# A change to a kernel

A Trainium2 kernel in Tile. Each change is traced through the code before it is run; then its result is given, and at the end why.

## The inputs

From the reference program:

~~~python
D_MODEL = 1024
BATCH = 1
SEQ = 256
DEPTH = 2
CHUNK = 64
EPS = 1e-6
ROPE_BASE = 10000.0
RET_HEADS = 4
RET_DIM = 128
RET_VDIM = 128
ATT_HEADS = 8
ATT_DIM = 64
ATT_LEFT_CHUNKS = 8
REL_CLIP = 128
REL_SIZE = CHUNK - 1 + REL_CLIP + 1
SB_HEADS = 16
SB_DIM = 64
SB_BLOCK = 128
N_EXPERTS = 16
N_GROUPS = 4
TOP_K = 2
D_EXPERT = 512
N_EVEN = (DEPTH + 1) // 2
N_ODD = DEPTH // 2
RET_W = RET_HEADS * RET_DIM
RET_VW = RET_HEADS * RET_VDIM
ATT_W = ATT_HEADS * ATT_DIM
EVEN_IN = 2 * RET_W + 2 * RET_VW + 3 * ATT_W
EVEN_MIX = RET_VW + ATT_W
EVEN_SPLITS = (RET_W, 2 * RET_W, 2 * RET_W + RET_VW, 2 * RET_W + 2 * RET_VW,
               2 * RET_W + 2 * RET_VW + ATT_W, 2 * RET_W + 2 * RET_VW + 2 * ATT_W)
SB_W = SB_HEADS * SB_DIM
ODD_IN = 3 * SB_W
HEAD_DIM = 64
ROPE_DIM = HEAD_DIM // 4
ROPE_THETA = 500000.0
Q_BLOCK = 128
FOX_HEADS = D_MODEL // (2 * HEAD_DIM)
NSA_HEADS = D_MODEL // (2 * HEAD_DIM)
NSA_KV_GROUPS = 2
NSA_HPG = NSA_HEADS // NSA_KV_GROUPS
def setup_inputs(seed=0):
    out = dict(first_inputs(seed))
    for name, value in second_inputs(seed + 1).items():
        if name != "x":
            out[name + "_2"] = value
    return out
def setup_inputs(seed=0):
    import zlib
    import numpy as np
    out = dict(_drawn_inputs(seed))
    spreads = {}
    factors = {'att_q_norm_g': 8.0,
     'att_k_norm_g': 3.837,
     'ev_cmp_pos_k_2': 29.431,
     'ev_cmp_pos_v_2': 4.089,
     'od_lambda_2': 8.0,
     'od_subln_g_2': 64.0,
     'att_rel_bias': 3.241}
    for name, (base, spread) in spreads.items():
        noise = np.random.default_rng([zlib.crc32(name.encode()), seed]).standard_normal(out[name].shape)
        drawn = base * np.exp(spread * noise) if base else spread * noise
        out[name] = __import__('jax').numpy.asarray(drawn.astype(out[name].dtype))
    for name, factor in factors.items():
        out[name] = (out[name] * factor).astype(out[name].dtype)
    return out
~~~

## The kernel

This version passes the check below. Parts that the changes do not touch are left out, as marked.

~~~python
import math
from collections import deque
from contextlib import ExitStack, contextmanager
import numpy as np
import concourse.bass as bass
import concourse.tile as tile
from concourse import mybir
from concourse._compat import with_exitstack
F32 = mybir.dt.float32
F32R = mybir.dt.float32r
BF16 = mybir.dt.bfloat16
I32 = mybir.dt.int32
# ... lines 13 to 15 left out
PSUM = bass.MemoryType.PSUM
DRAM = bass.MemoryType.DRAM
P = 128
D = 1024
S = 256
# ... lines 21 to 29 stand in the diff
MID = 1
NE = 16
DE = 512
DFF = 2816
_INS = [
    "x", "c", "ada_w", "ada_b", "norm1_g", "norm2_g", "even_w_in", "even_w_out", "att_q_norm_g",
    "att_k_norm_g", "att_rel_bias", "odd_w_in", "odd_w_out", "router_w", "router_b", "exp_w_gate",
    "exp_w_up", "exp_w_down", "mem_2", "positions_2", "sandwich_g_2", "mem_norm_g_2", "ev_w_in_2",
# ... lines 38 to 42 left out
def _pack(parts):
    offs, cols, n = {}, [], 0
    for name, a in parts:
        a = np.asarray(a, np.float32)
        full = np.zeros((P, a.shape[1]), np.float32)
        full[: a.shape[0]] = a
        offs[name] = (n, a.shape[0], a.shape[1])
        cols.append(full)
        n += a.shape[1]
    return np.ascontiguousarray(np.concatenate(cols, axis=1)), offs
def shape_constants():
# ... lines 54 to 67 left out
        ("before", np.tile(np.concatenate([np.arange(4)[None, :] > np.arange(4)[:, None],
                                           np.arange(4)[None, :] < np.arange(4)[:, None]], axis=1).reshape(1, 32), (P, 1))),
# ... lines 70 to 94 left out
    hot = (np.arange(192)[:, None] == idx[None, :]).astype(np.float32)
    first, fo = _pack([
# ... lines 97 to 101 left out
    return {"keep": keep, "masks": masks, "first": first, "hot": np.ascontiguousarray(hot)}, ko, fo
class Net:
    def __init__(self, ctx, tc, I, C, ko, fo):
# ... lines 105 to 109 left out
        self.ring = en(tc.tile_pool(name="ring", bufs=RING))
        self.hl = en(tc.tile_pool(name="hl", bufs=HL))
        self.sp = en(tc.tile_pool(name="sp", bufs=2))
        self.htp = en(tc.tile_pool(name="ht", bufs=1))
        self.turn, self.nload = [self.ring] * RING, 0
# ... lines 115 to 120 left out
    def phase(self, name, ring=0, shared=False):
        tc = self.tc
        with ExitStack() as es:
            private = es.enter_context(tc.tile_pool(name=name, bufs=1, reuse_waits="tile"))
            if ring:
                extra = es.enter_context(tc.tile_pool(name=name + "_ring", bufs=ring, reuse_waits="tile"))
                self.turn = [self.ring] * RING + [extra] * ring + ([self.hl] * HL + [self.htp] if shared else [])
            self.nload = 0
            yield private
            self.turn, self.nload = [self.ring] * RING, 0
# ... lines 131 to 135 left out
    def bank(self, shape, name="bk", dt=F32):
        t = self.ps.tile([P, 512], dt, tag="bk", name=name)
        n = int(np.prod(shape[1:]))
        v = t[:, :n]
        if len(shape) == 3:
            v = v.rearrange("p (a b) -> p a b", a=shape[1])
        elif len(shape) == 4:
            v = v.rearrange("p (a b c) -> p a b c", a=shape[1], b=shape[2])
        return v[: shape[0]]
    def tr(self, out, in_):
        n = in_.shape[0]
        self.nc.tensor.transpose(out, in_, self.k("ident")[:n, :n])
    def copy(self, out, in_):
        self.flip ^= 1
        if self.flip:
            self.nc.scalar.copy(out, in_)
        else:
            self.nc.vector.tensor_copy(out, in_)
    def split(self, src, hi, lo):
        self.nc.scalar.copy(hi, src)
        self.nc.vector.tensor_tensor(lo, src, hi.bitcast(F32), op=ALU.subtract)
    def load(self, src):
        k, n = src.shape[0] // P, src.shape[1]
        pool = self.turn[self.nload % len(self.turn)]
        self.nload += 1
        raw = pool.tile([P, k, n], F32, tag="hTlo" if pool is self.htp else "w", name="w")
        self.nc.sync.dma_start(raw, src.rearrange("(k p) n -> p k n", p=P))
        return raw
    def wsplit(self, src):
        pin = self.tc.keep_in_program_order
        a, b = src.shape[1:]
        w = self.hl.tile([P, 2, a, b], F32R, tag="w", name="hl")
        pin(self.nc.scalar.copy(w[:, 0], src))
        pin(self.nc.vector.tensor_tensor(w[:, 1], src, w[:, 0].bitcast(F32), op=ALU.subtract))
# ... lines 170 to 174 left out
    def plan_rows(self, W):
        nk, n = W.shape[0] // P, W.shape[1]
        kr, ku = self.cut_rows(nk, n)
        for k in range(0, nk, ku):
            k1 = k // kr * kr
            self.stream.append((W, (W.tensor.name, W.offset, k1), W[P * k1:P * (k1 + kr), :], (slice(None), slice(k - k1, k - k1 + ku))))
    def plan_cols(self, W):
        for b in range(W.shape[1] // P):
            c0 = 256 * (b // 2)
            self.stream.append((W, (W.tensor.name, W.offset, c0), W[:, c0:c0 + 256],
                                (slice(None), slice(None), slice(128 * (b % 2), 128 * (b % 2) + 128))))
    def plan_out(self, W, order=None):
        nk = W.shape[0] // P
        kr = min(nk, 4)
        for k1 in (order or range(0, nk, 2))[::kr // 2]:
            for c in range(2):
                for k0 in range(0, kr, 2):
                    self.stream.append((W, (W.tensor.name, W.offset, k1, c), W[P * k1:P * (k1 + kr), 512 * c:512 * c + 512],
                                        (slice(None), slice(k0, k0 + 2))))
    def plan_ffn(self, l):
        def raw(w, f):
            W, c0 = self.I[w][l], 256 * (f // 2)
            src = W[c0:c0 + 256, :] if w == "ffn_wd_2" else W[:, c0:c0 + 256]
            b = f % 2
            sl = (slice(None), slice(b, b + 1)) if w == "ffn_wd_2" else \
                (slice(None), slice(None), slice(128 * b, 128 * b + 128))
            self.stream.append((W, (w, l, c0), src, sl))
        for f in range(DFF // P + 1):
            if f < DFF // P:
                raw("ffn_wg_2", f)
                raw("ffn_wu_2", f)
            if f:
                raw("ffn_wd_2", f - 1)
# ... lines 208 to 249 left out
    def split_ahead(self, n):
        if self.hold:
            n = 1 if n > AHEAD else PRE
        while len(self.split_units) < n and self.stream and self.stream[0] is not None \
                and (self.live < HL or not self.split_units):
            W, key, src, sl = self.stream.popleft()
            if key not in self.raws:
                self.raws[key] = self.load(src)
            self.split_units.append((W, self.wsplit(self.raws[key][sl])))
            self.live += 1
    def prefetch(self, n):
        for e in list(self.stream)[:n]:
            if e is None:
                return
            W, key, src, sl = e
            if key not in self.raws:
                self.raws[key] = self.load(src)
    def unit(self, W):
        self.split_ahead(1 + AHEAD)
        w, u = self.split_units.popleft()
        assert w.offset == W.offset and w.tensor is W.tensor
# ... lines 271 to 274 left out
    def resume(self):
        if self.stream and self.stream[0] is None:
# ... lines 277 to 284 left out
        mm = self.nc.tensor.matmul
        mm(out, lh, rh, start=start, stop=False)
        mm(out, lh, rl, start=False, stop=False)
        mm(out, ll, rh, start=False, stop=stop)
# ... lines 289 to 294 left out
    def tick(self):
# ... lines 296 to 299 left out
        for w in list(self.light):
            w[1] += w[2]
            while w[1] >= 1 and w in self.light:
                self.step(w)
    def step(self, w):
        w[1] -= 1
        if next(w[0], self) is self:
# ... lines 307 to 312 left out
    def fill(self, n):
        self.owed += n
        while self.owed >= 1 and self.todo:
            if next(self.todo[0], self) is self:
# ... lines 317 to 329 left out
    def settle(self):
        while self.light:
            self.step(self.light[0])
        self.flush()
    def pipe(self, n, steps, fills):
        for i in range(n + len(steps) - 1):
            for s, step in enumerate(steps):
                if 0 <= i - s < n:
                    step(i - s)
                    self.fill(fills(i) if callable(fills) else fills)
    def lin_rows(self, hT, W, evac):
        hi, lo = hT
        nk, n = W.shape[0] // P, W.shape[1]
        ku = self.cut_rows(nk, n)[1]
        units = []
        for t in range(2):
            ps = self.bank([P, n], name="lin")
            for k0 in range(0, nk, ku):
# ... lines 348 to 350 left out
                for k in range(k0, k0 + ku):
                    sl = (slice(None), k, slice(128 * t, 128 * t + 128))
                    self.mm3(ps, (hi[sl], lo[sl]), (wh[:, k - k0, :], wl[:, k - k0, :]), k == 0, k == nk - 1)
# ... lines 354 to 358 left out
    def lin_cols(self, hT, W, evac):
        hi, lo = hT
        for b in range(W.shape[1] // P):
            wh, wl = self.unit(W)
            ps = self.bank([P, 256], name="linc")
            for k0 in range(0, KD, 4):
                for k in range(k0, k0 + 4):
                    self.mm3(ps, (wh[:, k, :], wl[:, k, :]), (hi[:, k, :], lo[:, k, :]), k == 0, k == KD - 1)
# ... lines 367 to 370 left out
    def rstd(self, ss, n, name="rstd"):
        r = self.sp.tile(list(ss.shape) if n else [P, 1], F32, tag=name, name=name)
# ... lines 373 to 376 left out
        flat = r if len(r.shape) == 2 else r.rearrange("p a b -> p (a b)")
        self.nc.gpsimd.tensor_tensor(flat, flat, self.half[:, 0:flat.shape[1]], op=ALU.pow)
        return r
    def hT_tiles(self):
        return (self.htp.tile([P, KD, S], F32R, tag="hThi", name="hThi"),
                self.htp.tile([P, KD, S], F32R, tag="hTlo", name="hTlo"))
    def norm_rows(self, src, ts, xn, tx):
        nc = self.nc
        ss = self.sp.tile([P, 2], F32, tag="ss", name="ss")
        for c in range(2):
            junk = self.sp.tile([P, 512], BF16, tag="jk", name="jk", bufs=1)
            nc.scalar.activation(junk, src[:, ts, 512 * c:512 * c + 512], AF.Square, scale=D ** -0.5,
                                 accum_out=ss[:, c:c + 1])
        r = self.rstd(ss, 0)
        nc.vector.tensor_scalar(xn[:, tx, :], src[:, ts, :], r, None, op0=ALU.mult)
        return r
    def norm_turn(self, xn, tx, k0):
        ps = self.bank([P, 4, P], name="tr")
        for k in range(4):
            self.tr(ps[:, k, :], xn[:, tx, 128 * (k0 + k):128 * (k0 + k + 1)])
        return ps
    def norm_cols(self, ps, hT, t, k0, A=None, B=None, act=None):
        nc = self.nc
        sl = (slice(None), slice(k0, k0 + 4), slice(128 * t, 128 * t + 128))
        hi, lo = hT[0][sl], hT[1][sl]
        if A is None:
# ... lines 403 to 406 left out
        if k0 == 0 if act is None else act:
            for k in range(4):
                if B is None:
# ... lines 410 to 413 left out
        else:
            nc.vector.tensor_tensor(f, ps, a.unsqueeze(2).to_broadcast([P, 4, P]), op=ALU.mult)
            if B is not None:
                nc.vector.tensor_tensor(f, f, B[:, k0:k0 + 4].unsqueeze(2).to_broadcast([P, 4, P]), op=ALU.add)
        self.split(f, hi, lo)
    def norm_tile(self, src, ts, xn, tx, hT, t, A=None, B=None):
        self.norm_rows(src, ts, xn, tx)
        for k0 in range(0, KD, 4):
            self.norm_cols(self.norm_turn(xn, tx, k0), hT, t, k0, A, B)
            yield
    def norm_T(self, src, A, B=None, hT=None):
        xn = self.sp.tile([P, 2, D], F32, tag="xn", name="xn", bufs=1)
        hT = hT or self.hT_tiles()
        for t in range(2):
            self.run(self.norm_tile(src, t, xn, t, hT, t, A, B))
# ... lines 429 to 433 left out
    def rows_T(self, rows, oT, k0, n, t, scale=None):
# ... lines 435 to 440 left out
        sl = (slice(None), slice(k0, k0 + n), slice(128 * t, 128 * t + 128))
        if scale is None:
            nc.scalar.copy(hi[sl], ps)
            nc.vector.tensor_tensor(lo[sl], ps, hi[sl].bitcast(F32), op=ALU.subtract)
        else:
            nc.scalar.activation(hi[sl], ps, AF.Copy, scale=scale)
            nc.vector.scalar_tensor_tensor(lo[sl], ps, scale, hi[sl].bitcast(F32), op0=ALU.mult, op1=ALU.subtract)
# ... lines 448 to 518 left out
    def ada(self, n):
        nc, I = self.nc, self.I
        for l, w, half in [self.ada_todo.popleft() for _ in range(n)]:
# ... lines 522 to 527 left out
            for r in range(2):
                raw = self.load(I["ada_w"][l][512 * r:512 * r + 512, 512 * c:512 * c + 512])
# ... lines 530 to 557 left out
    def out_start(self, oT, W, ks, parts, order=None):
# ... lines 559 to 574 left out
    def out_part(self, t, c, k0):
# ... lines 576 to 580 left out
        for k in range(2):
            sl = (slice(None), k0 + k, slice(128 * t, 128 * t + 128))
# ... lines 583 to 586 left out
    def out_end(self, done):
        op = self.op
        for t in range(2):
            for c in range(2):
                self.hold = t and c
                for k0 in op["order"]:
                    if k0 not in op["ks"] or (t, c) not in op["parts"]:
                        self.out_part(t, c, k0)
            done(t, [op["ps"][t, c] for c in range(2)])
    def add_gated(self, gate):
        nc = self.nc
        def done(t, ps):
            for c in range(2):
                tmp = self.sp.tile([P, 512], F32, tag="e2", name="gt2")
                sl = slice(512 * c, 512 * c + 512)
                nc.vector.tensor_tensor(tmp, ps[c], gate[:, sl], op=ALU.mult)
                (nc.vector if t else nc.gpsimd).tensor_tensor(self.x[:, t, sl], self.x[:, t, sl], tmp, op=ALU.add)
        return done
    def post_norm(self, ps, t, gbc):
        nc = self.nc
        ss = self.sp.tile([P, 2], F32, tag="pss", name="pss")
        for c in range(2):
            junk = self.sp.tile([P, 512], BF16, tag="jk", name="jk", bufs=1)
            nc.scalar.activation(junk, ps[c], AF.Square, scale=D ** -0.5, accum_out=ss[:, c:c + 1])
# ... lines 611 to 618 left out
    def gain_rows(self, l, s):
        g = self.sp.tile([P, D], F32, tag="gate", name="gain")
# ... lines 621 to 628 left out
    def att_rows(self, ap, qT, kT, more=None, mask=None, scale=1.0, tag=""):
        nc = self.nc
        ps = self.bank([P, 384], name="sc")
        mm = nc.tensor.matmul
        mm(ps[:, 0:128], qT[:, 0:128], kT[:, 0:128], start=True, stop=False)
        mm(ps[:, 128:384], qT[:, 128:256], kT[:, 0:256], start=False, stop=False)
        if more is not None:
# ... lines 636 to 644 left out
        for t, sl in ((0, slice(0, 128)), (1, slice(128, 384))):
            nc.scalar.activation(p[:, sl], ps[:, sl], AF.Exp, bias=mx[:, t:t + 1], scale=scale,
                                 accum_out=sm[:, t:t + 1])
        return p, sm
    def p_T(self, ap, p, bufs=2):
# ... lines 650 to 654 left out
        self.copy(pT, ps)
        return pT
    def av_rows(self, o, sl, pT, v, vs):
        mm = self.nc.tensor.matmul
        mm(o[0][:, sl], pT[:, 0:128], v[:, 0, vs], start=True, stop=True)
        mm(o[1][:, sl], pT[:, 128:256], v[:, 0, vs], start=True, stop=False)
        mm(o[1][:, sl], pT[:, 256:384], v[:, 1, vs], start=False, stop=True)
    def weights_rows(self, ap, qT, kT, more=None, mask=None, gate=None):
# ... lines 663 to 665 left out
        if gate is not None:
            V.tensor_tensor(sm, sm, gate, op=ALU.mult)
        for t, cs in ((0, slice(0, 128)), (1, slice(128, 384))):
            V.tensor_scalar(p[:, cs], p[:, cs], sm[:, t:t + 1], None, op0=ALU.mult)
        return p
    def both(self, o, pT, vs, first=True, last=True):
        for j, (oc, pc) in enumerate(((slice(0, 256), slice(0, 256)), (slice(128, 256), slice(256, 384)))):
            for b in range(2):
                self.nc.tensor.matmul(o[64 * b:64 * b + 64, oc], vs[b][:, j, :], pT[b][:, pc], start=first and j == 0,
                                      stop=last and j == 1, tile_position=(0, 64 * b))
    def finish(self, oT, o, k):
        self.nc.scalar.copy(oT[0][:, k, :], o)
        self.nc.vector.tensor_tensor(oT[1][:, k, :], o, oT[0][:, k, :].bitcast(F32), op=ALU.subtract)
    def rel_setup(self):
        nc, I = self.nc, self.I
        hot = self.sp.tile([96, 2, 384], F32, tag="xn", name="hot", bufs=1)
        self.dma(hot, self.C["hot"].rearrange("(a p) u -> p a u", p=96))
# ... lines 683 to 691 left out
        for a in range(2):
            nc.tensor.matmul(pe, rbT[:, a, :], hot[:, a, :], start=a == 0, stop=a == 1)
# ... lines 694 to 697 left out
    def mixer0(self):
        nc, I = self.nc, self.I
        W = I["even_w_in"][0]
        fo = self.fo
        with self.phase("m0") as ap:
            oT = ap.tile([P, KD, S], F32R, name="oTh"), ap.tile([P, KD, S], F32R, name="oTl")
            ft = ap.tile([P, self.C["first"].shape[1]], F32, name="ft")
# ... lines 705 to 707 left out
            self.turn = [self.ring] * RING + [self.hl] * HL
# ... lines 709 to 712 left out
            xn = self.sp.tile([P, 2, D], F32, tag="xn", name="xn", bufs=1)
            turned = {}
            for t in range(2):
                self.norm_rows(self.x, t, xn, t)
                for k0 in (0, 4):
                    turned[t, k0] = self.norm_turn(xn, t, k0)
            self.run(self.ada(2))
            self.turn, self.nload = [self.ring] * RING, 0
# ... lines 721 to 727 left out
            self.dma(ft, self.C["first"])
# ... lines 729 to 738 left out
            def rotated(dst):
                def evac(t, ps):
# ... lines 741 to 748 left out
                    nc.gpsimd.tensor_tensor(t1[:, :, 0, :], t1[:, :, 0, :], t2[:, :, 0, :], op=ALU.subtract)
                    nc.gpsimd.tensor_tensor(t1[:, :, 1, :], t1[:, :, 1, :], t2[:, :, 1, :], op=ALU.add)
                    def turn():
# ... lines 752 to 754 left out
                        self.copy(dst[:, :, 128 * t:128 * t + 128], pt)
                    self.later(4, turn)
                return evac
            def normed(i, g, scale):
                def evac(t, ps):
# ... lines 760 to 769 left out
                    if not att:
                        att["qk"] = self.sp.tile([P, 2, 4, S], F32, tag="xn", name="aqk", bufs=1)
# ... lines 772 to 785 left out
            run(lin(hT, cols(2), lambda t, ps: self.copy(rv[:, t, :], ps)))
# ... lines 787 to 798 left out
            def ret_out(h):
                sl = slice(128 * h, 128 * h + 128)
                self.av_rows(o, sl, rp[h], rv, sl)
# ... lines 802 to 821 left out
            values = lin(hT, cols(6), lambda t, ps: self.copy(av[:, t, :], ps))
# ... lines 823 to 850 left out
    def moe(self, l):
        nc, I, tc = self.nc, self.I, self.tc
        V = nc.vector
        mm = nc.tensor.matmul
        A, B = self.scale_shift(l, 1)
        with self.phase(f"moe{l}", MOE_RING, True) as mp:
            self.table("sigmoid_and_others")
            self.hold = False
            pin = tc.keep_in_program_order
# ... lines 860 to 862 left out
            rwa = self.sp.tile([P, KD, NE], F32, tag="gt", name="rwa")
            rwp = mp.tile([P, KD, 2, NE], F32R, name="rwp")
            V.tensor_tensor(rwa, self.rw, A.unsqueeze(2).to_broadcast([P, KD, NE]), op=ALU.mult)
            self.split(rwa, rwp[:, :, 0, :], rwp[:, :, 1, :])
            rwb = self.sp.tile([P, KD, NE], F32, tag="gt", name="rwb")
            V.tensor_tensor(rwb, self.rw, B.unsqueeze(2).to_broadcast([P, KD, NE]), op=ALU.mult)
            fold = mp.tile([2 * NE, NE], F32, name="fold")
            eye = self.k("ident")[0:2 * NE, :]
            V.tensor_tensor(fold, eye[:, 0:NE], eye[:, NE:2 * NE], op=ALU.add)
            rb = mp.tile([P, NE], F32, name="rb")
            V.tensor_reduce(rb, rwb.rearrange("p k e -> p e k"), axis=AX.X, op=ALU.add)
# ... lines 874 to 884 stand in the diff
                for k in range(KD):
                    for i in range(2):
                        mm(ps, rwp[:, k, :, :].rearrange("p a e -> p (a e)"), hT[i][:, k, 128 * t:128 * t + 128],
                           start=k + i == 0, stop=k + i == KD)
                lg[t] = self.sp.tile([2 * NE, P], F32, tag="gt", name="lg")
                nc.scalar.copy(lg[t], ps)
            def scored(t):
                pl = self.bank([P, NE], name="rlT")
# ... lines 893 to 913 stand in the diff
                c = self.sp.tile([P, n, 4, 8], F32, tag="gt", name=nm + "c")
                own = val.unsqueeze(3).to_broadcast([P, n, 4, 4])
                other = val.unsqueeze(2).to_broadcast([P, n, 4, 4])
                V.tensor_tensor(c[:, :, :, 0:4], other, own, op=ALU.is_gt)
# ... lines 918 to 920 left out
                r = mp.tile([P, n, 4], F32, name=nm + "r")
# ... lines 922 to 924 left out
            pair = mp.tile([P, 8, 6], F32, name="pair")
# ... lines 926 to 928 left out
            gs = mp.tile([P, 2, 4], F32, name="gs")
# ... lines 930 to 933 left out
            pick = mp.tile([P, 2, 16], BF16, name="pick")
# ... lines 935 to 942 left out
            rk = mp.tile([P, 2, 16], F32, name="rk")
# ... lines 944 to 947 left out
            cnt = mp.tile([1, 8], F32, name="cnt")
            V.tensor_reduce(cnt, pc.rearrange("p (a b) -> p a b", b=2), axis=AX.X, op=ALU.max)
            V.tensor_tensor(cnt[:, 7:8], cnt[:, 0:1], cnt[:, 7:8], op=ALU.max)
            cnti = mp.tile([1, 8], I32, name="cnti")
            V.tensor_copy(cnti, cnt)
            cs = mp.tile([P, 2, 16], F32, name="cs")
            V.tensor_tensor(cs, sc, pick, op=ALU.mult)
            den = mp.tile([P, 2], F32, name="den")
# ... lines 956 to 958 left out
            ch = mp.tile([P, 2, 16], F32R, name="ch")
            cl = mp.tile([P, 2, 16], F32R, name="cl")
            self.split(cs, ch, cl)
            def hot(ps, c0, n):
# ... lines 963 to 969 stand in the diff
                return ohs
            def gather(oh, hg, k0=0, k1=KD):
                n = hg.shape[2]
                per = min(512 // n, 4)
# ... lines 974 to 982 stand in the diff
                                             scale=A[:, k:k + 1], bias=B[:, k:k + 1])
            def places(oh, p, r, keep=True):
                pS = self.bank([P, 256], name="pS")
                pw = self.bank([P, 16], name="pw")
                for t in range(2):
                    self.tr(pS[:, 128 * t:128 * t + 128], oh[t].bitcast(F32))
                    mm(pw, oh[t], ch[:, t, :], start=t == 0, stop=False)
                    mm(pw, oh[t], cl[:, t, :], start=False, stop=t == 1)
                if keep:
                    Sm = mp.tile([P, 256], F32R, tag="Sm", name="Sm", bufs=3)
                    ws = mp.tile([P, 1], F32, tag="ws", name="ws", bufs=3)
                else:
                    Sm = self.sp.tile([P, 256], F32R, tag="e1", name="Sma")
                    ws = mp.tile([P, 1], F32, tag="wsa", name="wsa")
                nc.scalar.copy(Sm, pS)
                m = 32 if r else 64
                for i in range(P // m):
                    e = 2 * p + i % 2
# ... lines 1001 to 1023 stand in the diff
                pt = self.bank([P, 4, P], name="hT")
                for k in range(4):
                    self.tr(pt[:, k, :], hd[:, 128 * k:128 * k + 128])
                hidT = self.sp.tile([P, 4, P], F32, tag="e2", name="hidT")
                V.tensor_copy(hidT, pt)
                return hidT, Sm, ws
            def scatter(py, t, c, Sm, eh, el):
                mm(py, Sm, eh, start=True, stop=False)
                mm(py, Sm, el, start=False, stop=True)
                xs = self.x[:, t, 512 * c:512 * c + 512]
                V.tensor_tensor(xs, xs, py, op=ALU.add)
            def down(W, hidT, Sm, ws, last=False):
                eo = self.htp.tile([P, 4, 512], F32R, tag="hThi", name="eo")
                po = [self.bank([P, 512], name="po") for c in range(2)]
                for k0 in (0, 2):
                    for c in range(2):
                        for k in range(k0, k0 + 2):
                            for j in range(2):
                                pin(mm(po[c][64 * j:64 * j + 64, :], hidT[:, k, 64 * j:64 * j + 64],
                                       W[2][j][k // 2][:, k % 2, 512 * c:512 * c + 512], start=k == 0, stop=k == 3,
                                       tile_position=(0, 64 * j)))
                for c in range(2):
                    cs = slice(512 * c, 512 * c + 512)
                    of = self.sp.tile([P, 512], F32, tag="gt", name="of")
                    V.scalar_tensor_tensor(of, po[c], ws, gate[:, cs], op0=ALU.mult, op1=ALU.mult)
# ... lines 1049 to 1053 left out
                for c in range(2):
                    for t in range(2):
                        scatter(self.bank([P, 512], name="py"), t, c, Sm[:, 128 * t:128 * t + 128],
                                eo[:, c, :], eo[:, 2 + c, :])
            def more_up(p, r, W, hidT, keep):
                oh = hot((p,), 32 + 32 * r, 32)
                hg = self.sp.tile([P, KD, 64], F32, tag="e1", name="hga")
                gather(oh, hg)
                pp = self.bank([P, 512], name="pgu")
                for gu in ((0, 1),) if W else ((0,), (1,)):
                    w = W[:2] if W else [weights(src, 512, p) if c in gu else None
                                         for c, src in enumerate(("exp_w_gate", "exp_w_up"))]
                    for k in range(KD):
                        for c in gu:
                            for j in range(2):
                                i = 2 * c + j
                                mm(pp[32 * i:32 * i + 32, :], hg[:, k, 32 * j:32 * j + 32], w[c][j][k // 4][:, k % 4, :],
                                   start=k == 0, stop=k == KD - 1, tile_position=(0, 32 * i))
                twice = self.sp.tile([P, 2, 2, 64], F32R, tag="gt", name="ohd")
                for t in range(2):
                    V.tensor_copy(twice[:, t], oh[t].unsqueeze(1).to_broadcast([P, 2, 64]))
                Sm, ws = places([twice[:, t].rearrange("p c s -> p (c s)") for t in range(2)], p, r, keep)
                hd = self.sp.tile([P, 512], F32, tag="gt", name="hda")
                nc.scalar.copy(hd, pp)
                pt = self.bank([P, 4, P], name="hT")
                for k in range(4):
                    self.tr(pt[:, k, :], hd[:, 128 * k:128 * k + 128])
                nc.scalar.activation(hidT, pt[:, :, 0:64], AF.Silu)
                V.tensor_tensor(hidT, hidT, pt[:, :, 64:128], op=ALU.mult)
                return Sm, ws
            def more_down(p, W, hidT, Sm, ws):
                po = self.bank([P, 512], name="po")
                w = W[2] if W else weights("exp_w_down", 256, p)
                for k in range(4):
                    for i in range(4):
                        j, c = i % 2, i // 2
                        mm(po[32 * i:32 * i + 32, :], hidT[:, k, 32 * j:32 * j + 32],
                           w[j][k // 2][:, k % 2, 512 * c:512 * c + 512], start=k == 0, stop=k == 3,
                           tile_position=(0, 32 * i))
                of = self.sp.tile([P, 512], F32, tag="gt", name="of")
                for c in range(2):
                    h = slice(64 * c, 64 * c + 64)
                    V.scalar_tensor_tensor(of[h, :], po[h, :], ws[h, :], gate[h, 512 * c:512 * c + 512], op0=ALU.mult,
                                           op1=ALU.mult)
                eo = self.htp.tile([P, 4, 512], F32R, tag="hThi", name="eo")
                self.split(of, eo[:, 0, :], eo[:, 1, :])
                for c in range(2):
                    h = slice(64 * c, 64 * c + 64)
                    for t in range(2):
                        scatter(self.bank([P, 512], name="py"), t, c, Sm[h, 128 * t:128 * t + 128], eo[h, 0, :], eo[h, 1, :])
            def rounds(p, r, W):
                if r < 7:
                    with tc.If(count > 32 + 32 * r):
                        for pp, w in ((p, W), (0, None))[:1 + (p == 7)]:
                            hidT = self.sp.tile([P, 4, 64], F32, tag="gt", name="hidTa")
                            Sm, ws = more_up(pp, r, w, hidT, False)
                            more_down(pp, w, hidT, Sm, ws)
                        rounds(p, r + 1, W)
            engines = (mybir.EngineType.PE, mybir.EngineType.DVE, mybir.EngineType.Activation)
            def weights(src, step, p):
                w = I[src][l, 2 * p], I[src][l, 2 * p + 1]
                cut = [[self.load(w[j][k0:k0 + step, :]) for j in range(2)] for k0 in range(0, w[0].shape[0], step)]
                return list(zip(*cut))
            for p in range(8):
                W = [weights("exp_w_gate", 512, p), weights("exp_w_up", 512, p), weights("exp_w_down", 256, p)]
                if p:
                    count = nc.values_load(cnti[0:1, p:p + 1], min_val=0, max_val=S,
                                           engines=engines + (mybir.EngineType.SP,) * (p == 7))
                own = up(p, W)
                if p == 0:
                    down(W, *own)
                elif p < 7:
                    hidT = self.sp.tile([P, 4, 64], F32, tag="e2", name="hidTb")
                    with tc.If(count > 64):
                        Sm, ws = more_up(p, 1, W, hidT, True)
                        rounds(p, 2, W)
                    down(W, *own)
                    with tc.If(count > 64):
                        more_down(p, W, hidT, Sm, ws)
                else:
                    self.turn, self.nload = [self.ring] * RING, 0
                    rounds(p, 1, W)
                    self.resume()
                    down(W, *own, True)
    def mixer1(self):
        nc, I = self.nc, self.I
        W = I["odd_w_in"][0]
        V, Sc = nc.vector, nc.scalar
        mm = nc.tensor.matmul
        with self.phase("m1") as ap:
            oT = ap.tile([P, KD, S], F32R, name="oTh"), ap.tile([P, KD, S], F32R, name="oTl")
# ... lines 1145 to 1150 left out
            def dense(g):
# ... lines 1152 to 1155 left out
                yield from self.lin_rows(hT, W[:, 2048 + 256 * g:2304 + 256 * g], lambda t, ps: self.copy(v[:, t, :], ps))
                yield from self.lin_cols(hT, W[:, 256 * g:256 * g + 256],
                                         lambda b, ps: Sc.activation(qT[:, b, :], ps, AF.Copy, scale=0.125))
                yield from self.lin_cols(hT, W[:, 1024 + 256 * g:1280 + 256 * g], lambda b, ps: self.copy(kT[:, b, :], ps))
# ... lines 1160 to 1183 left out
            def sums(i):
                z, *us = st[i]
                for u in us:
                    mm(z[:, 0:256], nuinc, u[:, 0:256], start=False, stop=False, skip_group_check=True)
                    mm(z[:, 128:256], nones, u[:, 256:384], start=False, stop=False, skip_group_check=True)
                    mm(z[:, 256:384], nuinc, u[:, 256:384], start=False, stop=u is us[1], skip_group_check=True)
# ... lines 1190 to 1192 left out
            def out(i):
# ... lines 1194 to 1197 left out
                vs = slice(64 * (i % 4), 64 * (i % 4) + 64)
                mm(o[b:b + 64, :], v[:, 0, vs], a[:, 0:256], start=True, stop=False, tile_position=(0, b))
                mm(o[b:b + 64, 128:256], v[:, 1, vs], a[:, 256:384], start=False, stop=True, tile_position=(0, b))
                if i % 2:
                    Sc.copy(oT[0][:, i // 2, :], o)
                    V.tensor_tensor(oT[1][:, i // 2, :], o, oT[0][:, i // 2, :].bitcast(F32), op=ALU.subtract)
# ... lines 1204 to 1211 left out
    def rope_setup(self):
        nc = self.nc
        V = nc.vector
        with self.tc.tile_pool(name="rp", bufs=1) as rp:
# ... lines 1216 to 1230 left out
            for nm, ph in (("cos2", 0.25), ("sin2", 0.0)):
                kq = rp.tile([P, 2, 8], F32, name="kq" + nm)
                V.tensor_scalar(kq, ang, 1.0 / two_pi, ph, op0=ALU.mult, op1=ALU.add)
                V.tensor_scalar(kq, kq, magic, None, op0=ALU.add)
                V.tensor_scalar(kq, kq, magic, None, op0=ALU.subtract)
# ... lines 1236 to 1239 left out
                if ph:
# ... lines 1241 to 1245 left out
    def rope_rows(self, view, t, nh):
# ... lines 1247 to 1254 left out
        G.tensor_tensor(x1, a[:, 0], a[:, 1], op=ALU.subtract)
        G.tensor_tensor(x2, a[:, 2], a[:, 3], op=ALU.add)
    def mixer2(self):
        nc, I = self.nc, self.I
        V, Sc, G = nc.vector, nc.scalar, nc.gpsimd
        mm = nc.tensor.matmul
        W = I["ev_w_in_2"][0]
        with self.phase("m2") as ap:
# ... lines 1263 to 1266 left out
            for i, nm in enumerate("kv"):
# ... lines 1268 to 1281 left out
            def rows(c0, n, more=None):
                def evac(t, ps):
                    self.copy(R[:, t, c0 - 1536:c0 - 1536 + n], ps)
                    if more is not None:
                        more(t)
                return self.lin_rows(hT, W[:, c0:c0 + n], evac)
            def dense(g):
                c0 = 256 * g
                if not fx:
                    fx["qk"] = self.sp.tile([P, 2, 4, S], F32, tag="xn", name="fqk", bufs=1)
# ... lines 1292 to 1295 left out
                yield from self.lin_cols(hT, W[:, 512 + c0:768 + c0], lambda b, ps: self.copy(k[:, 2 * g + b, :], ps))
                yield from self.lin_rows(hT, W[:, 1024 + c0:1280 + c0],
                                         lambda t, ps: self.copy(fx["v"][:, t, c0:c0 + 256], ps))
            def turn_k(t, br):
                pk = self.bank([P, P], name="nkT")
                self.tr(pk, R[:, t, (776, 1032)[br]:(904, 1160)[br]])
                self.copy(kT2[:, br, 128 * t:128 * t + 128], pk)
# ... lines 1303 to 1323 left out
            def forget():
# ... lines 1325 to 1330 left out
                V.scalar_tensor_tensor(e0, u, 0.0, e0, op0=ALU.min, op1=ALU.subtract)
# ... lines 1332 to 1339 left out
                V.tensor_tensor(fall[64:72, :], pg[64:72, :], fall[64:72, :].bitcast(F32), op=ALU.subtract)
            cz = {}
            def compressed():
                w1, Y = {nm: self.load(I[f"ev_cmp_w1_{nm}_2"][0]) for nm in "kv"}, {}
# ... lines 1344 to 1346 left out
                pp = self.bank([P, 2, 16], name="posT")
                for i in range(2):
                    self.tr(pp[:, i, :], pos[:, i, :])
                V.tensor_copy(posT, pp)
                for i, (nm, c0) in enumerate((("k", 520), ("v", 648))):
# ... lines 1352 to 1370 left out
                for nm in "kv":
# ... lines 1372 to 1378 left out
                    self.copy(part[-1], pc)
                    yield
                ph = self.bank([P, 2, 32], name="chs")
                for i in range(2):
                    mm(ph[:, i, :], part[i], self.k("sum32"), start=True, stop=True)
                V.tensor_copy(gx, ph)
# ... lines 1385 to 1420 left out
                V.tensor_tensor(cs, cs, cm.unsqueeze(3).to_broadcast([P, 2, 8, 16]), op=ALU.subtract)
# ... lines 1422 to 1485 left out
            first, second = dense(0), dense(1)
# ... lines 1487 to 1499 left out
        mm = nc.tensor.matmul
        W = I["od_w_in_2"][0]
# ... lines 1502 to 1601 left out
    def cross(self, l):
        nc, I = self.nc, self.I
        V, Sc = nc.vector, nc.scalar
        mm = nc.tensor.matmul
        with self.phase(f"ca{l}") as ap:
# ... lines 1607 to 1638 left out
            def out(h):
                self.need(values)
                sl = slice(64 * h, 64 * h + 64)
# ... lines 1642 to 1653 left out
    def ffn(self, l):
        nc, I = self.nc, self.I
        V, Sc = nc.vector, nc.scalar
        mm = nc.tensor.matmul
        with self.phase(f"ff{l}", 2) as ap:
# ... lines 1659 to 1663 left out
            def up(f):
                pp = self.bank([P, 2, 256], name="pgu")
# ... lines 1666 to 1765 left out
~~~

## The check

Each version is built for the chip and then run in the instruction-level simulator with its race detector on. The run must end, and the outputs must be finite and agree with the reference within bounds. A version can fail by a data race, a semaphore race, a deadlock, NaN or inf, wrong values, a read of memory that it has not written, or a refusal by the build. The simulator fills memory that was never written with NaN and refuses most reads of bytes that still belong to an earlier tile. Tile gives a tile its slot at its first write; tiles of one tag take their slots in the order in which the code first writes them, while other ready work may be reordered; a deadlock over slots is found when the kernel is built.

## Change 1, to the kernel above

~~~diff
--- before.py
+++ after.py
@@ -21,9 +21,9 @@
 KD = 8
 NEG = -float(2.0 ** 100)
 EPS = 1e-6
-RING = 4
-HL = 7
-MOE_RING = 4
+RING = 5
+HL = 6
+MOE_RING = 5
 AHEAD = 3
 PRE = 1
 ADA1 = 0.5
@@ -874,11 +874,9 @@
             pb = self.bank([P, NE], name="rb")
             mm(pb, self.k("ones"), rb, start=True, stop=True)
             V.tensor_copy(rb, pb)
-            xn = self.sp.tile([P, 2, D], F32, tag="xn", name="xn", bufs=1)
+            xn = mp.tile([P, 2, D], F32, name="xn")
             hi, lo = hT = self.hT_tiles()
             sc = mp.tile([P, 2, 16], F32, name="sc")
-            xh = mp.tile([P, 2, D], F32R, name="xh")
-            xl = mp.tile([P, 2, D], F32R, name="xl")
             lg, rs = {}, {}
             def logits(t):
                 ps = self.bank([2 * NE, P], name="rl")
@@ -893,21 +891,14 @@
                 mm(pl, lg[t], fold, start=True, stop=True)
                 V.scalar_tensor_tensor(sc[:, t, :], pl, rs[t], rb, op0=ALU.mult, op1=ALU.add)
                 nc.scalar.activation(sc[:, t, :], sc[:, t, :], AF.Sigmoid)
-            def parts(t):
-                for c in range(2):
-                    sl = (slice(None), t, slice(512 * c, 512 * c + 512))
-                    pin(nc.scalar.copy(xh[sl], xn[sl]))
-                    pin(nc.gpsimd.tensor_tensor(xl[sl], xn[sl], xh[sl].bitcast(F32), op=ALU.subtract))
             for t in range(2):
                 for k0 in (0, 4):
                     self.norm_cols(self.norm_turn(self.x, t, k0), hT, t, k0)
                 rs[t] = self.norm_rows(self.x, t, xn, t)
             for t in range(2):
                 logits(t)
-            parts(0)
             for t in range(2):
                 scored(t)
-            parts(1)
             sel = mp.tile([P, 2, 16], F32, name="sel")
             V.tensor_tensor(sel, sc, rbias.unsqueeze(1).to_broadcast([P, 2, 16]), op=ALU.add)
             def rank(val, n, nm):
@@ -963,7 +954,7 @@
                 m, ohs = 2 * len(ps), []
                 io = slots[:, c0:c0 + n].unsqueeze(1).to_broadcast([P, m, n])
                 for t in range(2):
-                    oh = mp.tile([P, m, n], F32R, tag=f"oh{m}{t}", name="oh")
+                    oh = mp.tile([P, m, n], F32R, tag=f"oh{n}{t}", name="oh")
                     e = rk[:, t, 2 * ps[0]:2 * ps[0] + m].unsqueeze(2).to_broadcast([P, m, n])
                     V.tensor_tensor(oh, e, io, op=ALU.is_equal)
                     ohs.append(oh.rearrange("p e s -> p (e s)"))
@@ -974,9 +965,9 @@
                 for b0 in range(k0, k1, per):
                     ph = self.bank([P, per, n], name="ph")
                     for b in range(per):
-                        for i, (t, xx) in enumerate(((0, xh), (0, xl), (1, xh), (1, xl))):
-                            mm(ph[:, b, :], xx[:, t, 128 * (b0 + b):128 * (b0 + b) + 128], oh[t],
-                               start=i == 0, stop=i == 3)
+                        for t in range(2):
+                            pin(mm(ph[:, b, :], xn[:, t, 128 * (b0 + b):128 * (b0 + b) + 128], oh[t].bitcast(F32),
+                                   start=t == 0, stop=t == 1))
                     for b in range(per):
                         k = b0 + b
                         nc.scalar.activation(hg[:, k, :], ph[:, b, :], AF.Identity,
@@ -1001,23 +992,19 @@
                     nc.scalar.copy(ws[m * i:m * i + m, :], pw[m * i:m * i + m, e:e + 1])
                 return Sm, ws
             def up(p, W):
-                new = p % 2 == 0
-                if new:
-                    hg = self.sp.tile([P, KD, 256], F32, tag="xn", name="hg", bufs=1)
-                    self.first = hot((p, p + 1), 0, 64), hg
-                    gather(*self.first, 0, 6)
-                oh, hg = self.first
-                q = slice(128 * (p % 2), 128 * (p % 2) + 128)
+                hg = self.sp.tile([P, KD, 128], F32, tag="xn", name="hg", bufs=2)
+                oh = hot((p,), 0, 64)
+                gather(oh, hg, 0, 4)
                 pg = self.bank([P, 512], name="pg")
                 pu = self.bank([P, 512], name="pu")
                 for w, pp in ((W[0], pg), (W[1], pu)):
                     for k in range(KD):
-                        if new and w is W[0] and k == 4:
-                            gather(oh, hg, 6, 8)
+                        if w is W[0] and k == 0:
+                            gather(oh, hg, 4, 8)
                         for j in range(2):
-                            pin(mm(pp[64 * j:64 * j + 64, :], hg[:, k, q][:, 64 * j:64 * j + 64], w[j][k // 4][:, k % 4, :],
+                            pin(mm(pp[64 * j:64 * j + 64, :], hg[:, k, 64 * j:64 * j + 64], w[j][k // 4][:, k % 4, :],
                                    start=k == 0, stop=k == KD - 1, tile_position=(0, 64 * j)))
-                Sm, ws = places([oh[t][:, q] for t in range(2)], p, 0)
+                Sm, ws = places(oh, p, 0)
                 hd = self.sp.tile([P, 512], F32, tag="e1", name="hd")
                 nc.scalar.activation(hd, pg, AF.Silu)
                 V.tensor_tensor(hd, hd, pu, op=ALU.mult)
~~~

### Trace

1. The diff, hunk by hunk.
 - Constants: `RING` 4 to 5, `HL` 7 to 6, `MOE_RING` 4 to 5. These touch pools `ring`, `hl`, `moe{l}_ring` and the list `self.turn`.
 - Setup of `moe`: `xn` moves from `sp` tag "xn" to `mp`; `xh` and `xl` go.
 - `parts` and its two calls go, with their pinned ScalarE and GpSimd instructions.
 - `hot`: the tag becomes `oh{n}{t}` instead of `oh{m}{t}`.
 - `gather`: four F32R products become two F32 ones on `xn` and `oh[t].bitcast(F32)`, pinned.
 - `up`: one `hg` [P,8,128] per pair with tag "xn", `bufs=2`; one `hot` per p; gather split 0..4 and 4..8; `places(oh, p, 0)`.

2. Is the new gather product right? For t=0 the flags are start=True, stop=False; for t=1 they are False, True. The operands are `xn[:, t, 128 columns]`, a [128,128] stationary tile, and `oh[t]`, [128, m*n]. With m=2, n=64 the output is [128,128], and `per = min(512 // 128, 4)` gives 4 blocks, so [P,4,128] F32 is 2 KiB, one bank. The old hi and lo parts sum to `xn`, so the sum is the same quantity. Each block finishes its group before the next block starts, so a later start that clears bits over the bank, as the Trainium skill's PSUM page describes, meets no open group. F32 operands are already used in `mm(pb, self.k("ones"), rb, ...)`. This closes.

3. Who writes `xn` before the first read? `norm_rows(self.x, t, xn, t)` writes `xn[:, tx, :]` for t=0 and t=1, both before the p loop. The new `mp` tile has one slot and keeps its bytes through the last `more_up`, which reads it in `gather`. The removed `parts` had `xh` and `xl` as its only outputs, and no printed line still reads them. This closes.

4. Do the `oh` tags collide? `up` uses n=64 (tags oh640, oh641; [P,2,64]), and `more_up` uses n=32 (oh320, oh321; [P,2,32]). The `up` tile is read in `places` inside the same `up`, before the next p writes it. The flattened width is 128, so `pS[:, 128t:128t+128]` and `pw` [P,16] match. This closes.

5. Does `up` fill `hg` before its use? `gather(oh, hg, 0, 4)` writes k 0..3, and at w=W[0], k=0 the second call writes 4..7 before any matmul of k=4. The index `64*j:64*j+64` covers the pair's two experts. The `pg` group opens after that gather, and `ph` is another bank tile. This closes.

6. Space. In the MoE phase `xh` and `xl` free 16 KiB, `xn` adds 8 KiB and one ring slot of [P,4,512] F32 adds 8 KiB. `RING + HL` stays 11 slots of 8 KiB. The tag "xn" in `sp` has `bufs=1` users at 8 KiB and now a `bufs=2` user at 4 KiB; whether this grows `sp` by 8 KiB cannot be decided, and the total cannot be formed from the printed lines. It remains an open risk.

7. Where does each weight load land? In `phase` with `shared`, `self.turn` is 5 ring + 5 extra + 6 hl + 1 htp = 17 entries; before it was 4+4+7+1 = 16. Each p calls `weights` three times with 4 loads: 12 loads. For p=1..6 the nested `rounds` pass only `(p, W)`, which loads nothing.
 - p=0: loads 0..11, ring 0..4, extra 5..9, hl 10..11.
 - p=1: loads 12..23, hl 12..15, htp 16, then ring from load 17.
 - p=7: loads 84..95. 84 mod 17 = 16, htp; 85..89 map to 0..4, all five ring slots; 90..94 map to 5..9, extra; 95 maps to 10, hl.
 With the old 16, 84 mod 16 = 4, so loads 84..95 covered positions 4..15: extra, hl and htp. No p=7 weight was in `ring`.

8. Which tiles are in the ring at p=7? The order in `weights` is k0 outer, j inner. Load 84 is gate k0=0 j=0; 85 is gate k0=0 j=1; 86 and 87 are gate k0=512; 88 and 89 are up k0=0. So the five ring slots hold gate and up weights of pair 7.

9. Does anything ask for ring slots while these tiles are still needed? At p=7, after `own = up(p, W)`, the code runs `self.turn, self.nload = [self.ring] * RING, 0` and `rounds(p, 1, W)`. The loop there is `for pp, w in ((p, W), (0, None))[:1 + (p == 7)]`. The first trip, `more_up(7, 1, W, ...)`, reads `W[:2]`. The second trip, with w=None, calls `weights("exp_w_gate", 512, 0)`: four `self.load` calls, all from `ring`, tag "w".
 Are pair 7's tiles released by then? After both trips comes `rounds(p, r + 1, W)`, whose `more_up(7, 2, W, ...)` again reads `w[c][j][k // 4]` with the same W. A tile is released only after all its accessors, and these reads lie later, in the nested `If`, up to r=6. The four new tiles must be first written before that nested block, but every one of the five ring slots waits for it. The nested block cannot be hoisted: an `If` is scheduled as one unit inside its parent after the pair-0 work, and each trip of it wants ring loads of its own. The slot wait is a cycle.

10. Could a runtime count avoid it? The nested blocks are built regardless of `count`, so slots are assigned at build time and the cycle does not depend on the data. The left-out lines of `moe` might add loads to `nload`; the printed ones do not, and the 12 non-ring entries exactly matching p=7's twelve loads under the old period shows the count of 96 was the arrangement relied on.

11. Weighing. The gather, tags and `xn` move close. The mixed `bufs` on tag "xn" is possible trouble for the build. The ring cycle at p=7 holds on every schedule: period 17 puts loads 85..89 in `ring`, where the pair-0 reloads must wait for readers that come after them. The forecast is a slot deadlock found when the kernel is built.

Verdict before the run: it deadlocks (chance of passing: 5 in 100).

### Result

The version was refused by the build.

~~~text
AssertionError: In a pool, same tags must have the same bufs, align_bytes and offset, but bufs 2 != 1 or align_bytes 32 != 32 or offset None != None for xn
  line 1750, in kernel: tile_net(tc, I, C, ko, fo, out)
  line 1707, in tile_net: net.moe(0)
  line 1109, in moe: own = up(p, W)
  line 995, in up: hg = self.sp.tile([P, KD, 128], F32, tag="xn", name="hg", bufs=2)
~~~

## Trying a fix

The message names tag "xn" of pool `sp`: `bufs=2` comes from the new `hg` in `up`, `bufs=1` from the earlier tiles of that tag, such as those in `mixer0`. Alignment 32 and offset None agree. Step 6 weighed only the space. A repair needs two 4 KiB halves under one slot; one 8 KiB tile per two values of p gives them and adds no space. Step 9's ring cycle lies behind this stop: period 17 puts five weights of pair 7 into `ring`. Starting `nload` at (5 - 84) mod 17 = 6 puts loads 84 to 95 at positions 5 to 16. With `hl` ahead of `extra`, the down weights, read after `resume`, hold no `hl` slot.

~~~diff
--- before.py
+++ after.py
@@ -125,5 +125,5 @@
             if ring:
                 extra = es.enter_context(tc.tile_pool(name=name + "_ring", bufs=ring, reuse_waits="tile"))
-                self.turn = [self.ring] * RING + [extra] * ring + ([self.hl] * HL + [self.htp] if shared else [])
+                self.turn = [self.ring] * RING + [self.hl] * (HL * shared) + [extra] * ring + [self.htp] * shared
             self.nload = 0
             yield private
@@ -993,5 +993,7 @@
                 return Sm, ws
             def up(p, W):
-                hg = self.sp.tile([P, KD, 128], F32, tag="xn", name="hg", bufs=2)
+                if p % 2 == 0:
+                    self.first = self.sp.tile([P, 2, KD, 128], F32, tag="xn", name="hg", bufs=1)
+                hg = self.first[:, p % 2]
                 oh = hot((p,), 0, 64)
                 gather(oh, hg, 0, 4)
@@ -1102,4 +1104,5 @@
                 cut = [[self.load(w[j][k0:k0 + step, :]) for j in range(2)] for k0 in range(0, w[0].shape[0], step)]
                 return list(zip(*cut))
+            self.nload = (RING - 84) % len(self.turn)
             for p in range(8):
                 W = [weights("exp_w_gate", 512, p), weights("exp_w_up", 512, p), weights("exp_w_down", 256, p)]
~~~

Every printed tile of tag "xn" in `sp` now has one buffer of at most 8 KiB. Pair 7 fills six `hl`, five `extra` and one `htp` slot, so the pair-0 reloads find `ring` tiles whose readers are all earlier. The counted MoE space falls by 1 KiB through the smaller `oh` tiles. Remaining risks are `HL` at 6 in the other phases, the left-out `resume`, and pinned products inside an `If`; a pass is more likely than not. Chance of passing: 66 in 100.

The patched version passed the check.

The run confirms that the patched version builds and passes; it was not run on a chip. One `hg` tile per two values of p cures the `bufs` mismatch. It gives up an overlap: the first writes of p = 2, 4 and 6 wait for the last reads of the pair before. The `nload` hunk answers an unseen ring cycle and the `self.turn` hunk keeps the down weights out of `hl`; neither is proven needed. The try's word "needs" was too strong: a separate tag with `bufs=2` would also meet the rule, at 8 KiB more of `sp`, and the printed lines do not show whether that fits.

## Why change 1 failed

Tiles of one tag in a pool share one set of slots, so the builder accepts one `bufs` value for the tag in that pool, in whichever function the tile stands, and checks it at the `tile()` call; the message states the rule. Before the change, every printed tile of `sp` with the tag "xn", the old `hg` included, asked for one buffer, in whichever function it stood.

On a chip. The build refuses this version, so no program exists and nothing reaches a chip.

The trace in hindsight. Step 6 saw the fault's line and went wrong. It noted "`bufs=1` users" beside "now a `bufs=2` user", then treated the mix only as a question of space. Whether a pool accepts two `bufs` for one tag was never tested against the printed `bufs=1` lines. Step 11 reduced it to "possible trouble for the build", ranked below the ring cycle, although the allocation comes first in `up(0, W)`, before any p=7 code. Its forecast of a slot deadlock is not what the build reported.

The arithmetic of step 7, period 17 and loads 84 to 95, recounts correctly. In step 9, the words "each trip of it wants ring loads of its own" are false: the trip for pair 7 is given `W` and loads nothing, and only the pair-0 trip loads. The cycle of step 9 was never seen: the failing build stopped before it, and the patched version moved the loads in the same try. Step 11's claim that it "holds on every schedule" is therefore untested. Step 10's remark that the old count "was the arrangement relied on" is an inference; no printed line states it.

To carry over. When a change gives a tile its own `bufs`, `align_bytes` or `offset`, compare that value with every other tile of the same tag in the same pool, in whichever function it stands; a mismatch is refused at the `tile()` call, before any question of space or slots.
